# A change to a kernel

A Trainium2 kernel in Tile. Each change is traced through the code before it is run; then its result is given, and at the end why.

## The inputs

From the reference program:

~~~python
D_MODEL = 1024
BATCH = 1
SEQ = 128
DEPTH = 2
DEC_BATCH = 1
DEC_SEQ = 512
PAST_LEN = 128
GRID_W = 64
N_EVEN = (DEPTH + 1) // 2
N_ODD = DEPTH // 2
N_MOD = 9
EPS = 1e-6
D_FF = 2816
ROPE_BASE = 10000.0
RET_HEADS = 4
RET_DK = 64
RET_DV = 128
RET_CHUNK = 128
SGU_GROUPS = 4
SGU_CH = 128
SGU_CHUNK = 128
DIFF_HEADS = 8
DIFF_DH = 64
Q_BLOCK = 128
EVEN_IN = 2 * RET_HEADS * RET_DK + 2 * RET_HEADS * RET_DV + 2 * SGU_GROUPS * SGU_CH
EVEN_MIX = RET_HEADS * RET_DV + SGU_GROUPS * SGU_CH
ODD_IN = 3 * DIFF_HEADS * 2 * DIFF_DH
ODD_MIX = DIFF_HEADS * 2 * DIFF_DH
kernel_name = "hybrid_diffusion_retention_sgu_diffattn_step"
_drawn_inputs = setup_inputs
def setup_inputs(seed: int = 0) -> dict:
    key = jax.random.key(seed)
    ks = jax.random.split(key, 24)
    def nrm(k, shape, s):
        return jax.random.normal(k, shape, jnp.float32) * s
    p = 1.0 - 2.0 ** (-5.0 - jnp.arange(RET_HEADS, dtype=jnp.float32))
    base_logit = jnp.log(p) - jnp.log1p(-p)
    return {
        'x_prompt': nrm(ks[0], (BATCH, SEQ, D_MODEL), 1.0),
        'x_sample': nrm(ks[1], (DEC_BATCH, DEC_SEQ, D_MODEL), 1.0),
        'state_ret_fwd': nrm(ks[2], (DEC_BATCH, N_EVEN, RET_HEADS, RET_DK, RET_DV), 0.5),
        'state_ret_bwd': nrm(ks[3], (DEC_BATCH, N_EVEN, RET_HEADS, RET_DK, RET_DV), 0.5),
        'cache_k': nrm(ks[4], (DEC_BATCH, N_ODD, PAST_LEN, DIFF_HEADS, 2 * DIFF_DH), 1.0),
        'cache_v': nrm(ks[5], (DEC_BATCH, N_ODD, PAST_LEN, DIFF_HEADS, 2 * DIFF_DH), 1.0),
        'c': nrm(ks[6], (DEC_BATCH, D_MODEL), 1.0),
        'c_ctx': nrm(ks[7], (D_MODEL,), 1.0),
        'ada_w': nrm(ks[8], (DEPTH, D_MODEL, N_MOD * D_MODEL), 0.5 * D_MODEL ** -0.5),
        'ada_b': nrm(ks[9], (DEPTH, N_MOD * D_MODEL), 0.02),
        'norm_g': 1.0 + nrm(ks[10], (DEPTH, 3, D_MODEL), 0.02),
        'ffn_w_in': nrm(ks[11], (DEPTH, 2, D_MODEL, 2 * D_FF), D_MODEL ** -0.5),
        'ffn_w_out': nrm(ks[12], (DEPTH, 2, D_FF, D_MODEL), D_FF ** -0.5),
        'even_w_in': nrm(ks[13], (N_EVEN, D_MODEL, EVEN_IN), D_MODEL ** -0.5),
        'even_w_out': nrm(ks[14], (N_EVEN, EVEN_MIX, D_MODEL), EVEN_MIX ** -0.5),
        'ret_decay_fwd': base_logit + nrm(ks[15], (N_EVEN, RET_HEADS), 0.1),
        'ret_decay_bwd': base_logit + nrm(ks[16], (N_EVEN, RET_HEADS), 0.1),
        'sgu_w': nrm(ks[17], (N_EVEN, SGU_GROUPS, SGU_CHUNK, SGU_CHUNK), SGU_CHUNK ** -0.5),
        'sgu_b': 1.0 + nrm(ks[18], (N_EVEN, SGU_GROUPS, SGU_CHUNK), 0.1),
        'odd_w_in': nrm(ks[19], (N_ODD, D_MODEL, ODD_IN), D_MODEL ** -0.5),
        'odd_w_out': nrm(ks[20], (N_ODD, ODD_MIX, D_MODEL), ODD_MIX ** -0.5),
        'diff_lambda': nrm(ks[21], (N_ODD, 4, DIFF_DH), 0.1),
        'diff_subln': 1.0 + nrm(ks[22], (N_ODD, 2 * DIFF_DH), 0.02),
        'final_norm': 1.0 + nrm(ks[23], (D_MODEL,), 0.02),
    }
def setup_inputs(seed=0):
    import zlib
    import numpy as np
    out = dict(_drawn_inputs(seed))
    spreads = {}
    factors = {'state_ret_fwd': 40.871,
     'state_ret_bwd': 44.795,
     'sgu_b': 4.042,
     'diff_subln': 31.442,
     'final_norm': 8.299}
    for name, (base, spread) in spreads.items():
        noise = np.random.default_rng([zlib.crc32(name.encode()), seed]).standard_normal(out[name].shape)
        drawn = base * np.exp(spread * noise) if base else spread * noise
        out[name] = __import__('jax').numpy.asarray(drawn.astype(out[name].dtype))
    for name, factor in factors.items():
        out[name] = (out[name] * factor).astype(out[name].dtype)
    return out
~~~

## The kernel

This version passes the check below. Parts that the changes do not touch are left out, as marked.

~~~python
import math
from contextlib import ExitStack
import numpy as np
import concourse.bass as bass
import concourse.tile as tile
from concourse import mybir
from concourse._compat import with_exitstack
F32 = mybir.dt.float32
F32R = mybir.dt.float32r
I32 = mybir.dt.int32
AF = mybir.ActivationFunctionType
ALU = mybir.AluOpType
AX = mybir.AxisListType
PSUM = bass.MemoryType.PSUM
P = 128
D = 1024
KD = D // P
TL = 512
TP = 128
T = TL + TP
DFF = 2816
KF = DFF // P
NMOD = 9
EPS = 1e-6
CHUNKS = (6, 8, 8)
HALVES = ((0, 256), (256, 640))
SEGS = (((0, 256, 0),), ((256, 512, 0), (512, 640, 1)))
NS, NT = 38, 8
MANUAL = False
OORD = (0, 1, 8, 2, 9, 3, 4, 10, 5, 6, 11, 7)
LAMBDA_INIT = 0.8 - 0.6 * math.exp(-0.3)
C_ID, C_ONE, C_COS, C_SIN = 0, 128, 256, 768
C_N = 1280
PHASES = ((0, 0), (0, 1), (0, 2), (1, 0), (1, 1), (1, 2))
R_DPOS, R_DNEG, R_MGE, R_MLE, R_QF, R_QB, R_KF, R_KB = 0, 128, 256, 384, 512, 640, 768, 769
R_N = 770
@with_exitstack
def trunk_kernel(
    ctx: ExitStack,
    tc: tile.TileContext,
    xT: bass.AP,
    condT: bass.AP,
    ada_w: bass.AP,
    ada_b: bass.AP,
    norm_g: bass.AP,
    fnorm: bass.AP,
    w_fin: bass.AP,
# ... lines 48 to 56 left out
    sgub: bass.AP,
    ckT: bass.AP,
    cv: bass.AP,
    lamp: bass.AP,
    subln: bass.AP,
    consts: bass.AP,
    rconsts: bass.AP,
    yT: bass.AP,
    o_rf: bass.AP,
    o_rb: bass.AP,
    o_ck: bass.AP,
    o_cv: bass.AP,
):
    nc = tc.nc
    V, S, PE = nc.vector, nc.scalar, nc.tensor
    cp = ctx.enter_context(tc.tile_pool(name="cp", bufs=1))
    wp = ctx.enter_context(tc.tile_pool(name="wp", bufs=1))
    ap_ = ctx.enter_context(tc.tile_pool(name="ap", bufs=1))
    tp = ctx.enter_context(tc.tile_pool(name="tp", bufs=1))
    pp = ctx.enter_context(tc.tile_pool(name="pp", bufs=1, space=PSUM))
    if MANUAL:
        ctx.enter_context(tc.manual_schedule())
    def sbig(name, dt=F32):
        return ap_.tile([P, T], dt, tag="s", bufs=NS, name=name)
    def stmp(name, dt=F32):
        return tp.tile([P, T], dt, tag="t", bufs=NT, name=name)
    def tiny(shape, name, dt=F32):
        return tp.tile(shape, dt, tag="y", bufs=40, name=name)
    def sml(shape, name, dt=F32):
        return tp.tile(shape, dt, tag="c", bufs=4, name=name)
    def psm(name):
        return pp.tile([P, 512], F32, tag="b", bufs=8, name=name)
    bgs = []
    def tick():
        for e in list(bgs):
            e[1] -= 1
            if e[1] < 0:
                step(e)
    def step(e):
        try:
            w = next(e[0])
            e[1] = w or 0
        except StopIteration:
            if e in bgs:
                bgs.remove(e)
    def spawn(gen, wait=0):
        e = [gen, wait]
        bgs.append(e)
        return e
    def finish(e):
        while e in bgs:
            step(e)
    def finish_all():
        while bgs:
            finish(bgs[0])
    cond_sb = cp.tile([P, KD, 2], F32, name="cond_sb")
    nc.scalar.dma_start(out=cond_sb, in_=condT)
    x = [cp.tile([P, T], F32, name=f"x{k}") for k in range(KD)]
    for k in range(KD):
        nc.scalar.dma_start(out=x[k], in_=xT[:, k, :])
    adab = cp.tile([P, 2, NMOD * KD], F32, name="adab")
    nc.gpsimd.dma_start(out=adab, in_=ada_b)
    ng = cp.tile([P, 7, KD], F32, name="ng")
    nc.gpsimd.dma_start(out=ng[:, 0:6, :], in_=norm_g)
    nc.gpsimd.dma_start(out=ng[:, 6, :], in_=fnorm)
    cst = cp.tile([P, C_N], F32, name="cst")
    nc.gpsimd.dma_start(out=cst[:, 0:256], in_=consts[:, 0:256])
    ident = cst[:, C_ID:C_ID + P]
    ones = cst[:, C_ONE:C_ONE + P]
    cosT = cst[:, C_COS:C_COS + TL]
    sinT = cst[:, C_SIN:C_SIN + TL]
    sc = cp.tile([P, KD, 32], F32, name="sc")
    V.memset(sc, 0.0)
    S.activation(out=sc[:, :, 0:2], in_=cond_sb, func=AF.Silu)
    mod = cp.tile([P, 2, NMOD * KD, 2], F32, name="mod")
    coefA = cp.tile([P, 6, KD, 2], F32, name="coefA")
# ... lines 133 to 147 left out
    def ada_groups(l, mods):
        return [("ada", l, m * 4 + j) for m in mods for j in range(4)]
    def ffn_order(l, s):
        r, b = [], 0
        for ci, n in enumerate(CHUNKS):
            r += [("fin", l, s, g) for g in range(b, b + n)]
            r += [("fout", l, s, ci, g) for g in range(4)]
            b += n
        return r
    def weave(ws, ads, start):
        r = list(ws[:start])
        for w in ws[start:]:
            if ads:
                r.append(ads.pop(0))
            r.append(w)
        return r + ads
# ... lines 164 to 171 left out
    raw, pcs = {}, {}
    nord = len(order)
    def emit_load():
        j = st["ld"]
        st["ld"] += 1
        k = order[j]
        t = wp.tile([P, KD * 256], F32, tag="raw", bufs=2, name=f"raw{j}")
        if k[0] == "ada":
            nc.sync.dma_start(out=t, in_=ada_w[k[1], k[2]])
        else:
            a, n = wtab[k]
            nc.sync.dma_start(out=t[:, :n * 256], in_=a[:, :n * 256])
        raw[j] = t
    def load_to(j):
        while st["ld"] <= min(j, nord - 1):
            emit_load()
    def split_piece():
# ... lines 189 to 196 left out
        hi = wp.tile([P, 4, 256], F32R, tag="whi", bufs=5, name=f"whi{j}_{h}")
        lo = wp.tile([P, 4, 256], F32R, tag="wlo", bufs=5, name=f"wlo{j}_{h}")
        hf = hi.rearrange("p k m -> p (k m)")[:, :n * 256]
        lf = lo.rearrange("p k m -> p (k m)")[:, :n * 256]
        t = raw[j][:, h * n * 256:(h + 1) * n * 256]
        S.activation(out=hf, in_=t, func=AF.Copy)
        V.tensor_tensor(out=lf, in0=t, in1=hf.bitcast(F32), op=ALU.subtract)
# ... lines 204 to 211 left out
    class Wt:
        def __init__(self, j):
            self.j = j
        def get(self, k):
            n = wtab[order[self.j]][1] // 2
            h = k // n
            while (self.j, h) not in pcs:
                assert len(pcs) < 5
                split_piece()
            hi, lo, _ = pcs[self.j, h]
            return hi[:, k - h * n, :], lo[:, k - h * n, :]
        def done(self):
            pcs.pop((self.j, 0))
            pcs.pop((self.j, 1))
            dead.add(self.j)
    dead = set()
    def splits(nxt):
        for h in range(2):
            yield 3
            while nxt < nord and nxt not in dead and (nxt, h) not in pcs:
                if len(pcs) < 5:
                    split_piece()
                else:
                    yield 0
    adae = [None]
    def next_group(key):
        while order[st["i"]][0] == "ada":
            if adae[0] is not None:
                finish(adae[0])
            adae[0] = spawn(ada(order[st["i"]]))
            step(adae[0])
        j = st["i"]
        assert order[j] == key, (order[j], key)
        st["i"] += 1
        load_to(j + 2)
        nx = j + 1
        while nx < nord and order[nx][0] == "ada":
            nx += 1
        spawn(splits(nx), 1)
        return Wt(j)
    def ada(key):
        j = st["i"]
        st["i"] += 1
        load_to(j + 1)
        t = raw.pop(j).rearrange("p (k m) -> p k m", k=KD)
        l, g = key[1], key[2]
        ps = psm(f"adaps{l}_{g}")
        for k in range(KD):
            j = k % 4
            PE.matmul(ps[32 * j:32 * j + 32, 0:256], sc[:, k, :], t[:, k, :],
                      start=(k < 4), stop=(k >= 4))
        c = sml([P, 256], f"adac{l}_{g}")
        V.tensor_copy(out=c, in_=ps[:, 0:256])
        yield 3
        for m in range(2):
            PE.transpose(ps[:, 256 + m * P:256 + (m + 1) * P], c[:, m * P:(m + 1) * P], ident)
        yield 1
        r = tiny([P, 2, 2], f"adar{l}_{g}")
        V.tensor_reduce(out=r, in_=ps[:, 256:512].rearrange("p (m j c) -> p m c j", m=2, j=4)[:, :, 0:2, :],
                        axis=AX.X, op=ALU.add)
        mv = mod[:, l, 2 * g:2 * g + 2, :]
        V.tensor_tensor(out=mv, in0=r, in1=adab[:, l, 2 * g:2 * g + 2].unsqueeze(2).broadcast_to([P, 2, 2]), op=ALU.add)
        md, off = (2 * g) // KD, (2 * g) % KD
        if md in (1, 4, 7):
            n = l * 3 + md // 3
            V.scalar_tensor_tensor(
                out=coefA[:, n, off:off + 2, :], in0=mv, scalar=1.0,
                in1=ng[:, n, off:off + 2].unsqueeze(2).broadcast_to([P, 2, 2]), op0=ALU.add, op1=ALU.mult)
        if md in (2, 8):
            V.tensor_scalar(out=mv, in0=mv, scalar1=0.5, scalar2=None, op0=ALU.mult)
    def rsqrt(out, m, n, name):
        h = tiny([P, n], name + "h")
        V.tensor_scalar(out=h, in0=m, scalar1=-0.5, scalar2=None, op0=ALU.mult)
        y = tiny([P, n], name + "y", I32)
        V.tensor_scalar(out=y, in0=m.bitcast(I32), scalar1=-0.5, scalar2=float(0x5F3759DF), op0=ALU.mult, op1=ALU.add)
        y = y.bitcast(F32)
        for it in range(3):
            a = tiny([P, n], f"{name}a{it}")
            o = out if it == 2 else tiny([P, n], f"{name}o{it}")
            if n <= 3:
# ... lines 292 to 294 left out
                for i in range(n):
                    c = slice(i, i + 1)
                    V.scalar_tensor_tensor(out=o[:, c], in0=a[:, c], scalar=1.5, in1=y[:, c], op0=ALU.add, op1=ALU.mult)
            else:
                V.tensor_tensor(out=a, in0=y, in1=y, op=ALU.mult)
                V.tensor_tensor(out=a, in0=a, in1=h, op=ALU.mult)
                V.scalar_tensor_tensor(out=o, in0=a, scalar=1.5, in1=y, op0=ALU.add, op1=ALU.mult)
            y = o
            yield 1
    def split(src, name):
        hi, lo = sbig(name + "h", F32R), sbig(name + "l", F32R)
        S.activation(out=hi, in_=src, func=AF.Copy)
        V.tensor_tensor(out=lo, in0=src, in1=hi.bitcast(F32), op=ALU.subtract)
        return hi, lo
    nacc = {}
    def norm_acc(i, hf, k):
        t0, t1 = HALVES[hf]
        n = t1 - t0
        if (i, hf) not in nacc:
            acc = stmp(f"nq{i}{hf}")
            nacc[i, hf] = acc
            S.activation(out=acc[:, :n], in_=x[k][:, t0:t1], func=AF.Square)
        else:
            acc = nacc[i, hf]
            q = stmp(f"nq{i}{hf}{k}")
            S.activation(out=q[:, :n], in_=x[k][:, t0:t1], func=AF.Square)
            V.tensor_tensor(out=acc[:, :n], in0=acc[:, :n], in1=q[:, :n], op=ALU.add)
# ... lines 322 to 327 left out
        ps = psm(name + "p")
# ... lines 329 to 331 left out
        V.tensor_scalar(out=m, in0=ps[:, 0:nb], scalar1=1.0 / D, scalar2=EPS, op0=ALU.mult, op1=ALU.add)
# ... lines 333 to 341 left out
    def new_h(name):
        return [(sbig(f"{name}h{k}", F32R), sbig(f"{name}l{k}", F32R)) for k in range(KD)]
# ... lines 344 to 350 left out
        hi, lo = hs[i][k]
# ... lines 352 to 381 left out
    def need_h(i, hf, k):
        while prod[i, hf] <= k:
            step(chains[i, hf])
    def mm3(o, W, mcol, k, act, hf, start, stop):
        t0, t1 = HALVES[hf]
        o = o[:, 0:t1 - t0]
        ahi, alo = act
        wh, wl = W.get(k)
        wh = wh[:, mcol * P:(mcol + 1) * P]
        wl = wl[:, mcol * P:(mcol + 1) * P]
        PE.matmul(o, wh, ahi[:, t0:t1], start=start, stop=False)
        PE.matmul(o, wh, alo[:, t0:t1], start=False, stop=False)
        PE.matmul(o, wl, ahi[:, t0:t1], start=False, stop=stop)
        tick()
    def mm_fm(o, W, mcol, acts, hf, ks=None):
        ks = list(range(len(acts))) if ks is None else ks
        for i, k in enumerate(ks):
            mm3(o, W, mcol, k, acts[k], hf, i == 0, i == len(ks) - 1)
    def first_pair(i, keys, names):
        Ws = [next_group(keys[0])]
        h = hs[i]
        ps = {}
        for hf in range(2):
            if hf == 0:
                for a in range(2):
                    for j in range(2):
                        ps[a, j, 0] = psm(f"{names[a]}{j}0")
                for k in range(KD):
                    need_h(i, 0, k)
                    for a in range(2):
                        if a == 1 and k == 0:
                            Ws.append(next_group(keys[1]))
                        for j in range(2):
                            mm3(ps[a, j, 0], Ws[a], j, k, h[k], 0, k == 0, k == KD - 1)
                yield ps, 0
            else:
                for a in range(2):
                    for j in range(2):
                        ps[a, j, 1] = psm(f"{names[a]}{j}1")
                    for k in range(KD):
                        need_h(i, 1, k)
                        for j in range(2):
                            mm3(ps[a, j, 1], Ws[a], j, k, h[k], 1, k == 0, k == KD - 1)
                    Ws[a].done()
                    yield ps, 1 + a
    def mm_tm(out, W, acts, tb):
        for k in range(KD):
            ahi, alo = acts[k]
            wh, wl = W.get(k)
            a0, a1 = ahi[:, tb * P:(tb + 1) * P], alo[:, tb * P:(tb + 1) * P]
            PE.matmul(out, a0, wh, start=(k == 0), stop=False)
            PE.matmul(out, a1, wh, start=False, stop=False)
            PE.matmul(out, a0, wl, start=False, stop=(k == KD - 1))
            tick()
    def x_update(ps, m, l, gmod, hf):
        t0 = HALVES[hf][0]
        for a, b, c in SEGS[hf]:
            V.scalar_tensor_tensor(out=x[m][:, a:b], in0=ps[:, a - t0:b - t0],
                                   scalar=mod[:, l, gmod * KD + m, c:c + 1], in1=x[m][:, a:b],
                                   op0=ALU.mult, op1=ALU.add)
    def out_proj(keys, acts, l, gmod, nxt, ks=None):
        for gi, key in enumerate(keys):
            W = next_group(key)
            nm = "op" + "_".join(str(v) for v in key[1:])
            last = nxt is not None and gi == 3
            seq = [(j, hf) for hf in range(2) for j in range(2)] if last else [(j, hf) for j in range(2) for hf in range(2)]
            for j, hf in seq:
                ps = psm(f"{nm}_{j}{hf}")
                mm_fm(ps, W, j, acts, hf, ks)
                x_update(ps, 2 * gi + j, l, gmod, hf)
                if nxt is not None:
                    norm_acc(nxt, hf, 2 * gi + j)
                if (j, hf) == seq[-1]:
                    W.done()
                if last and j == 1:
                    chains[nxt, hf] = spawn(norm_chain(nxt, hf, 3 if hf == 0 else 6))
    def ffn(i, l, s, nxt):
        base = 0
        for ci, n in enumerate(CHUNKS):
            acts = []
            def start_g(g):
                nm = f"a{l}{s}{g}"
                return [sbig(nm + "h", F32R), sbig(nm + "l", F32R), stmp(nm + "s")]
            def fin_half(e, pg, pu, hf):
                ahi, alo, sg = e
                t0, t1 = HALVES[hf]
                S.activation(out=sg[:, t0:t1], in_=pg[:, :t1 - t0], func=AF.Silu)
                V.tensor_tensor(out=sg[:, t0:t1], in0=sg[:, t0:t1], in1=pu[:, :t1 - t0], op=ALU.mult)
                if hf == 1:
                    S.activation(out=ahi, in_=sg, func=AF.Copy)
                    V.tensor_tensor(out=alo, in0=sg, in1=ahi.bitcast(F32), op=ALU.subtract)
            g0 = base
            if base == 0:
                es = [start_g(0), start_g(1)]
                for ps, stg in first_pair(i, [("fin", l, s, 0), ("fin", l, s, 1)], [f"pf{l}{s}{a}" for a in range(2)]):
                    for a in ((0, 1) if stg == 0 else (stg - 1,)):
                        fin_half(es[a], ps[a, 0, min(stg, 1)], ps[a, 1, min(stg, 1)], min(stg, 1))
                acts += [e[:2] for e in es]
                g0 = 2
            for g in range(g0, base + n):
                W = next_group(("fin", l, s, g))
# ... lines 483 to 485 left out
                for j in range(2):
                    ps = [psm(f"p{'gu'[j]}{l}{s}{g}{hf}") for hf in range(2)]
                    for hf in range(2):
                        mm_fm(ps[hf], W, j, h, hf)
                        t0, t1 = HALVES[hf]
                        if j == 0:
                            S.activation(out=sg[:, t0:t1], in_=ps[hf][:, :t1 - t0], func=AF.Silu)
                        else:
                            V.tensor_tensor(out=sg[:, t0:t1], in0=sg[:, t0:t1], in1=ps[hf][:, :t1 - t0], op=ALU.mult)
                W.done()
                S.activation(out=ahi, in_=sg, func=AF.Copy)
                V.tensor_tensor(out=alo, in0=sg, in1=ahi.bitcast(F32), op=ALU.subtract)
                acts.append(e[:2])
            lastf = nxt if ci == len(CHUNKS) - 1 else None
            if i == 0 and ci == 1:
                spawn(even_tables())
            out_proj([("fout", l, s, ci, g) for g in range(4)], acts, l, 2 if s == 0 else 8, lastf)
            base += n
    def rope(dst, src, name):
        sw = stmp(name + "w")
        V.stream_shuffle(out=sw[:, :TL], in_=src[:, :TL], mask=[(i + 16) % 32 for i in range(32)])
        V.tensor_tensor(out=sw[:, :TL], in0=sw[:, :TL], in1=sinT, op=ALU.mult)
        V.tensor_tensor(out=dst[:, :TL], in0=src[:, :TL], in1=cosT, op=ALU.mult)
        V.tensor_tensor(out=dst[:, :TL], in0=dst[:, :TL], in1=sw[:, :TL], op=ALU.add)
    def evac(dst, ps, hf, func=AF.Copy, scale=1.0):
        t0, t1 = HALVES[hf]
        S.activation(out=dst[:, t0:t1], in_=ps[:, :t1 - t0], func=func, scale=scale)
    def proj_fm(key, h, name, dsts, func=(AF.Copy, AF.Copy), scale=(1.0, 1.0), after=None):
        W = next_group(key)
        for j in range(2):
            for hf in range(2):
                ps = psm(f"{name}{j}{hf}")
                mm_fm(ps, W, j, h, hf)
                evac(dsts[j], ps, hf, func[j], scale[j])
            if j == 1:
                W.done()
            if after is not None:
                after(j)
    def proj_tm(key, h, name, func, after=None):
        W = next_group(key)
        r = [sbig(f"{name}{j}") for j in range(2)]
        for tb0 in (0, 2, 4):
            ps = psm(f"{name}p{tb0}")
            nb = min(2, 5 - tb0)
            for i in range(nb):
                mm_tm(ps[:, i * 256:(i + 1) * 256], W, h, tb0 + i)
            for j in range(2):
                S.activation(out=r[j][:, tb0 * P:(tb0 + nb) * P].rearrange("p (b c) -> p b c", c=P),
                             in_=ps[:, :nb * 256].rearrange("p (b j c) -> p b j c", j=2, c=P)[:, :, j, :], func=func)
        W.done()
        return r
    def transpose5(src, name):
        pa, pb = psm(name + "a"), psm(name + "b")
        for n in range(5):
            PE.transpose((pa if n < 4 else pb)[:, (n % 4) * P:(n % 4 + 1) * P], src[:, n * P:(n + 1) * P], ident)
        return ((pa[:, 0:512], 0, 512, 4), (pb[:, 0:P], 512, 640, 1))
    def rms_blocks(t, name, rows=None):
        sq = stmp(name + "q")
        S.activation(out=sq, in_=t, func=AF.Square)
        m = tiny([P, 5], name + "m")
        V.tensor_reduce(out=m, in_=sq.rearrange("p (n c) -> p n c", n=5), axis=AX.X, op=ALU.add)
        V.tensor_scalar(out=m, in0=m, scalar1=1.0 / P, scalar2=EPS, op0=ALU.mult, op1=ALU.add)
        r = tiny([P, 5], name + "r")
        yield 1
        yield from rsqrt(r, m, 5, name)
        for n in range(5):
            c = slice(n * P, (n + 1) * P)
            if rows is None:
                V.tensor_scalar(out=t[:, c], in0=t[:, c], scalar1=r[:, n:n + 1], scalar2=None, op0=ALU.mult)
            else:
                V.scalar_tensor_tensor(out=t[:, c], in0=t[:, c], scalar=r[:, n:n + 1], in1=rows, op0=ALU.mult, op1=ALU.mult)
    tabs = []
    def even_tables():
        nc.gpsimd.dma_start(out=cst[:, 256:], in_=consts[:, 256:])
        rc = [sbig("rc0"), sbig("rc1")]
        nc.gpsimd.dma_start(out=rc[0], in_=rconsts[:, 0:640])
        nc.gpsimd.dma_start(out=rc[1][:, 0:R_N - 640], in_=rconsts[:, 640:R_N])
        dq = tiny([P, 12], "dq")
        nc.gpsimd.dma_start(out=dq, in_=dec)
        z = tiny([P, 12], "dz")
        nd = tiny([P, 12], "dn")
        yield 8
        V.tensor_scalar(out=nd, in0=dq, scalar1=-1.0, scalar2=None, op0=ALU.mult)
        V.tensor_tensor(out=nd, in0=nd, in1=dq, op=ALU.min)
        S.activation(out=z, in_=nd, func=AF.Exp)
        yield 2
        s2 = tiny([P, 12], "ds2")
        V.tensor_scalar(out=s2, in0=z, scalar1=2.0, scalar2=None, op0=ALU.add)
        V.reciprocal(out=s2, in_=s2)
        s1 = cp.tile([P, 12], F32, name="ds1")
        V.tensor_tensor(out=s1, in0=z, in1=s2, op=ALU.mult)
        V.tensor_tensor(out=s2, in0=s1, in1=s1, op=ALU.mult)
        acc = tiny([P, 12], "dacc")
        V.tensor_scalar(out=acc, in0=s2, scalar1=1.0 / 19, scalar2=1.0 / 17, op0=ALU.mult, op1=ALU.add)
        for c in (15, 13, 11, 9, 7, 5, 3, 1):
            V.tensor_tensor(out=acc, in0=acc, in1=s2, op=ALU.mult)
            V.tensor_scalar(out=acc, in0=acc, scalar1=1.0 / c, scalar2=None, op0=ALU.add)
            yield 0
        V.tensor_tensor(out=acc, in0=acc, in1=s1, op=ALU.mult)
        V.tensor_scalar(out=dq, in0=dq, scalar1=0.0, scalar2=None, op0=ALU.min)
        lg = cp.tile([P, 12], F32, name="lg")
        V.scalar_tensor_tensor(out=lg, in0=acc, scalar=-2.0, in1=dq, op0=ALU.mult, op1=ALU.add)
        DT = sbig("DT")
        for h in range(4):
            a = stmp(f"dta{h}")
            S.activation(out=a[:, 0:P], in_=rc[0][:, R_DPOS:R_DPOS + P], func=AF.Exp, scale=lg[:, h:h + 1])
            S.activation(out=a[:, P:2 * P], in_=rc[0][:, R_DNEG:R_DNEG + P], func=AF.Exp, scale=lg[:, 4 + h:5 + h])
            V.tensor_tensor(out=a[:, 0:2 * P], in0=a[:, 0:2 * P], in1=rc[0][:, R_MGE:R_MGE + 2 * P], op=ALU.mult)
            V.tensor_tensor(out=DT[:, h * P:(h + 1) * P], in0=a[:, 0:P], in1=a[:, P:2 * P], op=ALU.add)
            yield 1
        QD = sbig("QD")
        for t in range(2):
            S.activation(out=QD[:, (2 * t) * P:(2 * t + 1) * P], in_=rc[0][:, R_QF:R_QF + P], func=AF.Exp,
                         scale=lg[:, 8 + t:9 + t])
            S.activation(out=QD[:, (2 * t + 1) * P:(2 * t + 2) * P], in_=rc[1][:, R_QB - 640:R_QB - 640 + P],
                         func=AF.Exp, scale=lg[:, 10 + t:11 + t])
        kd = cp.tile([P, 8], F32, name="kd")
        S.activation(out=kd[:, 0:4], in_=lg[:, 0:4], func=AF.Exp, scale=rc[1][:, R_KF - 640:R_KF - 639])
        S.activation(out=kd[:, 4:8], in_=lg[:, 4:8], func=AF.Exp, scale=rc[1][:, R_KB - 640:R_KB - 639])
        cd = cp.tile([P, 4], F32, name="cd")
        S.activation(out=cd, in_=lg[:, 8:12], func=AF.Exp, scale=128.0)
        tabs.extend([DT, QD, kd, cd])
    def even_mixer(i, nxt):
        DT, QD, kd, cd = tabs
        qT, kT = [None] * 2, [None] * 2
        qr = [stmp(f"qr{t}") for t in range(2)]
        kr = [stmp(f"kr{t}") for t in range(2)]
        for ps, stg in first_pair(i, [("ein", 0), ("ein", 1)], ["eq", "ek"]):
            hf = min(stg, 1)
            for a in ((0, 1) if stg == 0 else (stg - 1,)):
                for j in range(2):
                    evac((qr, kr)[a][j], ps[a, j, hf], hf, scale=(0.125, 1.0)[a])
        h = hs[i]
        for raw_, dst, nm in ((qr, qT, "q"), (kr, kT, "k")):
            for t in range(2):
                d = sbig(f"{nm}T{t}")
                rope(d, raw_[t], f"{nm}ro{t}")
                V.tensor_copy(out=d[:, TL:T], in_=raw_[t][:, TL:T])
                dst[t] = d
        v = proj_tm(("ein", 2), h, "ev0", AF.Copy)
        on = [sbig(f"on{n}") for n in range(4)]
        def ret_pair(t):
            ktp = transpose5(kT[t], f"ktp{t}")
            kdec = []
            for d in range(2):
                kk = sbig(f"kd{t}{d}")
                for src, c0, c1, nn in ktp:
                    kb = kd[:, 4 * d + 2 * t:4 * d + 2 * t + 2].unsqueeze(1).unsqueeze(3).broadcast_to([P, nn, 2, 64])
                    V.tensor_tensor(out=kk[:, c0:c1].rearrange("p (n h d) -> p n h d", h=2, d=64),
                                    in0=src.rearrange("p (n h d) -> p n h d", h=2, d=64), in1=kb, op=ALU.mult)
                kdec.append(kk)
                yield 1
            qd = []
            for d in range(2):
                qq = sbig(f"qd{t}{d}")
                tb = QD[:, (2 * t + d) * P:(2 * t + d + 1) * P].unsqueeze(1).broadcast_to([P, 4, P])
                V.tensor_tensor(out=qq[:, :TL].rearrange("p (n c) -> p n c", n=4),
                                in0=qT[t][:, :TL].rearrange("p (n c) -> p n c", n=4), in1=tb, op=ALU.mult)
                qd.append(qq)
                yield 1
            Ss = []
            sls = (list(range(4)), [3, 2, 1, 0])
            for d, s0 in enumerate((s0f, s0b)):
                Sd = sbig(f"S{t}{d}")
                Ss.append(Sd)
                n0 = sls[d][0]
                nc.gpsimd.dma_start(out=Sd[:, n0 * P:(n0 + 1) * P], in_=s0[:, t, :])
            for i_ in range(4):
                for d in range(2):
# ... lines 655 to 657 left out
                    for j in range(2):
                        PE.matmul(up[:, j * P:(j + 1) * P], kdec[d][:, n * P:(n + 1) * P],
                                  v[2 * t + j][:, n * P:(n + 1) * P], start=True, stop=True)
                    yield 2
                    for j in range(2):
                        rows = slice(64 * j, 64 * j + 64)
                        if i_ < 3:
                            V.scalar_tensor_tensor(
                                out=Sd[rows, sl[i_ + 1] * P:(sl[i_ + 1] + 1) * P],
                                in0=Sd[rows, n * P:(n + 1) * P], scalar=cd[rows, 2 * d + t:2 * d + t + 1],
                                in1=up[rows, j * P:(j + 1) * P], op0=ALU.mult, op1=ALU.add)
                        else:
                            V.tensor_copy(out=Sd[rows, 4 * P:5 * P], in_=up[rows, j * P:(j + 1) * P])
            for d in range(2):
                nc.gpsimd.dma_start(out=(o_rf, o_rb)[d][:, t, :], in_=Ss[d][:, 4 * P:5 * P])
            for n in range(5):
                cs = slice(n * P, (n + 1) * P)
# ... lines 675 to 695 left out
        def ret_all():
            yield 2
            yield from ret_pair(0)
            yield from ret_pair(1)
# ... lines 700 to 706 left out
        def vn_all():
            for g in range(4):
                yield from rms_blocks(vs[g], f"vn{g}")
        vne = spawn(vn_all())
        acts = [None] * 8
        def sgu(g, gu):
# ... lines 713 to 724 left out
            yield 1
            acts[4 + g] = split(t, f"sgo{g}")
        def gate(g, gg):
            for src, c0, c1, nn in transpose5(on[g], f"ot{g}"):
                V.tensor_tensor(out=gg[:, c0:c1], in0=gg[:, c0:c1], in1=src, op=ALU.mult)
            yield 1
            acts[g] = split(gg, f"reo{g}")
        for gp in range(2):
            gu = [stmp(f"gu{2 * gp + j}") for j in range(2)]
            if gp == 0:
                def after(j, gu=gu):
                    if j == 1:
                        finish(vne)
                    if j == 1:
                        for q in range(2):
                            spawn(sgu(q, gu[q]), 3 * q)
            else:
                def after(j, gu=gu):
                    spawn(sgu(2 + j, gu[j]))
            proj_fm(("ein", 6 + gp), h, f"eu{gp}", gu, (AF.Gelu_apprx_tanh,) * 2, after=after)
        finish(ret)
        for gp in range(2):
            gg = [stmp(f"gg{2 * gp + j}") for j in range(2)]
            proj_fm(("ein", 8 + gp), h, f"eg{gp}", gg, (AF.Silu,) * 2,
                    after=lambda j, gp=gp, gg=gg: spawn(gate(2 * gp + j, gg[j])))
        finish_all()
        out_proj([("eout", g) for g in range(4)], acts, 0, 5, nxt, [4, 5, 6, 7, 0, 1, 2, 3])
    def odd_mixer(i, nxt):
        lpt = stmp("lpt")[:, 0:256]
        nc.gpsimd.dma_start(out=lpt, in_=lamp)
        sl_ = cp.tile([P, P], F32, name="subln_sb")
        nc.gpsimd.dma_start(out=sl_, in_=subln)
        V.tensor_scalar(out=sl_, in0=sl_, scalar1=1.0 - LAMBDA_INIT, scalar2=None, op0=ALU.mult)
        pr = stmp("lpr")[:, 0:128].rearrange("p (a d) -> p a d", a=2)
        l4 = lpt.rearrange("p (a b d) -> p a b d", a=2, b=2)
        V.tensor_tensor(out=pr, in0=l4[:, :, 0, :], in1=l4[:, :, 1, :], op=ALU.mult)
        ls = tiny([P, 2], "lsum")
        V.tensor_reduce(out=ls, in_=pr, axis=AX.X, op=ALU.add)
        S.activation(out=ls, in_=ls, func=AF.Exp)
        nlam = cp.tile([P, 1], F32, name="nlam")
        V.scalar_tensor_tensor(out=nlam, in0=ls[:, 1:2], scalar=-LAMBDA_INIT, in1=ls[:, 0:1], op0=ALU.add, op1=ALU.subtract)
        outs = [None] * 8
        vv = {}
        def do_v(gp):
            r = proj_tm(("oin", 8 + gp), hs[i], f"ov{gp}", AF.Copy)
            for j in range(2):
                vv[2 * gp + j] = r[j]
                nc.gpsimd.dma_start(out=o_cv[:, (2 * gp + j) * P:(2 * gp + j + 1) * P], in_=r[j][:, TL:T])
        ready = {}
        def prep(hd, qr, kr):
            q, k = stmp(f"oqq{hd}"), stmp(f"okk{hd}")
            nc.gpsimd.dma_start(out=k[:, TL:T], in_=ckT[:, hd, :])
            cvt = sml([P, 2 * P], f"ocv{hd}")
            nc.gpsimd.dma_start(out=cvt[:, 0:P], in_=cv[:, hd * P:(hd + 1) * P])
            rope(q, qr, f"oqo{hd}")
            V.tensor_copy(out=q[:, TL:T], in_=qr[:, TL:T])
            qh = split(q, f"oqs{hd}")
            yield 1
            kt = psm(f"okt{hd}")
            PE.transpose(kt[:, 0:P], kr[:, TL:T], ident)
            ko = sml([P, 2 * P], f"oko_{hd}")
            S.copy(out=ko[:, 0:P], in_=kt[:, 0:P])
            nc.gpsimd.dma_start(out=o_ck[:, hd * P:(hd + 1) * P], in_=ko[:, 0:P])
            kp = sml([P, 2 * P], f"okp{hd}", F32R)
            S.activation(out=kp[:, 0:P], in_=kr[:, TL:T], func=AF.Copy)
            V.tensor_tensor(out=kp[:, P:2 * P], in0=kr[:, TL:T], in1=kp[:, 0:P].bitcast(F32), op=ALU.subtract)
            yield 1
            rope(k, kr, f"oko{hd}")
            kh = split(k, f"oks{hd}")
            ready[hd] = (qh, kh, kp, cvt)
        def scores(hd, qb):
            qh, kh, kp, cvt = ready[hd]
            qs = slice(qb * P, (qb + 1) * P)
            nk = T if qb < 4 else P
            nm = f"{hd}{qb}"
            ni = 2 if qb < 4 else 1
            mx = tiny([P, 2, 2], "amx" + nm)
            sm = tiny([P, 2, 2], "asm" + nm)
            nmx = tiny([P, 2], "anm" + nm)
            s2 = tiny([P, 2], "as2" + nm)
            pj = []
            sps = []
            for j in range(2):
                rows = slice(64 * j, 64 * j + 64)
                sps.append([psm(f"as{nm}{j}{a}") for a in range(ni)])
                for a in range(ni):
                    if qb < 4:
                        ks = slice(a * 320, (a + 1) * 320)
                        o, k0, k1 = sps[j][a][:, 0:320], kh[0][rows, ks], kh[1][rows, ks]
                    else:
                        o, k0, k1 = sps[j][a][:, 0:P], kp[rows, 0:P], kp[rows, P:2 * P]
                    PE.matmul(o, qh[0][rows, qs], k0, start=True, stop=False)
                    PE.matmul(o, qh[0][rows, qs], k1, start=False, stop=False)
                    PE.matmul(o, qh[1][rows, qs], k0, start=False, stop=True)
                    V.tensor_reduce(out=mx[:, j, a:a + 1], in_=o, axis=AX.X, op=ALU.max, negate=True)
                if ni == 2:
                    V.tensor_tensor(out=nmx[:, j:j + 1], in0=mx[:, j, 0:1], in1=mx[:, j, 1:2], op=ALU.min)
                    b = nmx[:, j:j + 1]
                else:
                    b = mx[:, j, 0:1]
                p_ = stmp(f"ap{nm}{j}")
                for a in range(ni):
                    w = 320 if qb < 4 else P
                    S.activation(out=p_[:, a * 320:a * 320 + w], in_=sps[j][a][:, 0:w], func=AF.Exp, bias=b,
                                 accum_out=(sm[:, j, a:a + 1] if ni == 2 else s2[:, j:j + 1]))
                pj.append(p_)
                if j == 0:
                    yield 0
            if ni == 2:
                V.tensor_tensor(out=s2, in0=sm[:, :, 0], in1=sm[:, :, 1], op=ALU.add)
            rs = tiny([P, 2], "ars" + nm)
            V.reciprocal(out=rs, in_=s2)
            lr = tiny([P, 1], "alr" + nm)
            V.scalar_tensor_tensor(out=lr, in0=s2[:, 0:1], scalar=rs[:, 1:2], in1=nlam, op0=ALU.mult, op1=ALU.mult)
            a = pj[1]
            V.scalar_tensor_tensor(out=a[:, :nk], in0=a[:, :nk], scalar=lr, in1=pj[0][:, :nk], op0=ALU.mult, op1=ALU.add)
            sres[hd, qb] = (a, rs)
        sres = {}
        def av(hd, qb, on):
            cvt = ready[hd][3]
            a, rs = sres.pop((hd, qb))
            nm = f"{hd}{qb}"
            nb = 5 if qb < 4 else 1
            ta, tb = psm("ata" + nm), psm("atb" + nm)
            aT = stmp("aaT" + nm)
            for b in range(nb):
                PE.transpose((ta if b < 4 else tb)[:, (b % 4) * P:(b % 4 + 1) * P], a[:, b * P:(b + 1) * P], ident)
            w = min(nb, 4) * P
            S.copy(out=aT[:, 0:w], in_=ta[:, 0:w])
            if nb == 5:
                S.copy(out=aT[:, 512:640], in_=tb[:, 0:P])
            yield 2
            op = tb[:, P:2 * P]
            for b in range(nb):
                if qb == 4:
                    val = vv[hd][:, TL:T]
                elif b < 4:
                    val = vv[hd][:, b * P:(b + 1) * P]
                else:
                    val = cvt[:, 0:P]
                PE.matmul(op, aT[:, b * P:(b + 1) * P], val, start=(b == 0), stop=(b == nb - 1))
            S.activation(out=on[:, qb * P:(qb + 1) * P], in_=op, func=AF.Copy, scale=rs[:, 0:1])
        def attn(hd):
            on = sbig(f"aon{hd}")
            for qb in range(6):
                if qb < 5:
                    yield from scores(hd, qb)
                    yield 2
                if qb > 0:
                    yield from av(hd, qb - 1, on)
                    yield 1
            spawn(fin(hd, on))
        def fin(hd, on):
            yield 2
            yield from rms_blocks(on, f"ao{hd}", sl_)
            yield 3
            of = stmp(f"aof{hd}")
            hi, lo = sbig(f"oo{hd}h", F32R), sbig(f"oo{hd}l", F32R)
            for src, c0, c1, nn in transpose5(on, f"aot{hd}"):
                S.copy(out=of[:, c0:c1], in_=src)
            yield 2
            S.activation(out=hi, in_=of, func=AF.Copy)
            V.tensor_tensor(out=lo, in0=of, in1=hi.bitcast(F32), op=ALU.subtract)
            outs[hd] = (hi, lo)
        qr = [stmp(f"oqr{n}") for n in range(2)]
        kr = [stmp(f"okr{n}") for n in range(2)]
        for ps, stg in first_pair(i, [("oin", 0), ("oin", 1)], ["oq0", "oq1"]):
            hf = min(stg, 1)
            for a in ((0, 1) if stg == 0 else (stg - 1,)):
                evac(qr[a], ps[a, 0, hf], hf, scale=0.125)
                evac(kr[a], ps[a, 1, hf], hf)
            if stg == 1:
                p0 = spawn(prep(0, qr[0], kr[0]))
        finish(p0)
        p1 = spawn(prep(1, qr[1], kr[1]), 8)
        done = [0]
        def attn_all():
            for hd in range(8):
                while hd not in ready or hd not in vv:
                    yield 0
                yield from attn(hd)
                done[0] = hd + 1
        at = None
        for key in OORD[2:]:
            if key >= 8:
                do_v(key - 8)
            else:
                while at is not None and done[0] < key - 2:
                    step(at)
                q_, k_ = stmp(f"oqr{key}"), stmp(f"okr{key}")
                proj_fm(("oin", key), hs[i], f"oq{key}", [q_, k_], scale=(0.125, 1.0))
                spawn(prep(key, q_, k_))
            if at is None:
                finish(p1)
                at = spawn(attn_all())
        while 7 not in ready:
            tick()
        finish_all()
        acts = outs
        out_proj([("oout", g) for g in range(4)], acts, 1, 5, nxt)
    for hf in range(2):
        for k in range(KD):
            norm_acc(0, hf, k)
    load_to(1)
    hs[0] = new_h("H0")
    rg = [norm_rstd(0, 0), norm_rstd(0, 1)]
    for g in range(4):
        for q in range(2):
            for _ in ada(order[st["i"]]):
                pass
        if g == 0:
            for r in rg:
                for _ in r:
                    pass
        if g < 3:
            for k in (2 * g, 2 * g + 1):
                norm_apply(0, 0, k)
    def rest0(hf):
        for k in range(6 if hf == 0 else 0, KD):
            norm_apply(0, hf, k)
            prod[0, hf] = k + 1
            yield 1
    prod[0, 0], prod[0, 1] = 6, 0
    chains[0, 0] = spawn(rest0(0))
    chains[0, 1] = spawn(rest0(1), 4)
    for i, (l, s) in enumerate(PHASES):
        if s == 1:
            (even_mixer if l == 0 else odd_mixer)(i, i + 1)
        else:
            ffn(i, l, s // 2, i + 1)
    finish_all()
_F = np.float32
def _const_tables():
# ... lines 958 to 960 left out
    cst[:, C_ONE:C_ONE + P] = 1.0
    t = np.arange(TL)
    row, col = (t // 64).astype(_F), (t % 64).astype(_F)
    freq = (_F(10000.0) ** (-np.arange(16, dtype=_F) / _F(16))).astype(_F)
    for q in range(P):
        r = q % 32
        pos = row if (q // 32) % 2 == 0 else col
        ang = (pos * freq[r % 16]).astype(_F).astype(np.float64)
        cst[q, C_COS:C_COS + TL] = np.cos(ang)
        cst[q, C_SIN:C_SIN + TL] = (-np.sin(ang) if r < 16 else np.sin(ang))
    rc = np.zeros((P, R_N), _F)
    k, q = p[:, None], p[None, :]
# ... lines 973 to 981 left out
def _pack(w, cols, ks):
    a = w[ks][:, cols]
    return a.reshape(len(ks) // P, P, len(cols)).transpose(1, 0, 2).reshape(P, -1)
def kernel(**inp):
    import concourse.bacc as _bacc
    from concourse.bass_utils import run_bass_kernel_spmd as _run
    I = {k: np.asarray(v) for k, v in inp.items()}
    ar = np.arange
    tr = lambda a: a.reshape(-1, KD, P).transpose(2, 1, 0)
    A = {}
# ... lines 992 to 1032 left out
    outs = [("yT", (P, KD, T)), ("o_rf", (P, 2, P)), ("o_rb", (P, 2, P)), ("o_ck", (P, D)), ("o_cv", (P, D))]
    nc = _bacc.Bacc("TRN2", target_bir_lowering=False, num_devices=1)
    arrays, args = {}, []
    for n, a in A.items():
        a = np.ascontiguousarray(a)
        arrays["in_" + n] = a
        args.append(nc.dram_tensor("in_" + n, a.shape, mybir.dt.from_np(a.dtype), kind="ExternalInput").ap())
    for n, s in outs:
        args.append(nc.dram_tensor("out_" + n, s, F32, kind="ExternalOutput").ap())
# ... lines 1042 to 1049 left out
~~~

## The check

Each version is built for the chip and then run in the instruction-level simulator with its race detector on. The run must end, and the outputs must be finite and agree with the reference within bounds. A version can fail by a data race, a semaphore race, a deadlock, NaN or inf, wrong values, a read of memory that it has not written, or a refusal by the build. The simulator fills memory that was never written with NaN and refuses most reads of bytes that still belong to an earlier tile. Tile gives a tile its slot at its first write; tiles of one tag take their slots in the order in which the code first writes them, while other ready work may be reordered; a deadlock over slots is found when the kernel is built. The race detector takes semaphore waits and drains, with what follows from them, as order. Queue order serves between TensorE's matmuls and transposes, except in the row-tile case below; on another engine it does not order a compute instruction's write after an earlier compute instruction's read, whatever the distance. It also counts as data races, when nothing orders them, two engines on one PSUM bank and 32-partition quadrant, reads included; two matmuls from different row tiles of one tiling mode into one bank and quadrant; and two Pool instructions in which different Q7 cores both read or both write the same 16 partitions, the cores being counted from each operand's start partition. A wait on an engine's compute instruction covers its earlier compute instructions. Most reads of SBUF or PSUM bytes last written under another tensor's name are refused, padding included.

## Change 1, to the kernel above

~~~diff
--- before.py
+++ after.py
@@ -26,7 +26,7 @@
 HALVES = ((0, 256), (256, 640))
 SEGS = (((0, 256, 0),), ((256, 512, 0), (512, 640, 1)))
 NS, NT = 38, 8
-MANUAL = False
+MANUAL = True
 OORD = (0, 1, 8, 2, 9, 3, 4, 10, 5, 6, 11, 7)
 LAMBDA_INIT = 0.8 - 0.6 * math.exp(-0.3)
 C_ID, C_ONE, C_COS, C_SIN = 0, 128, 256, 768
~~~

### Trace

1. The diff has one hunk. `MANUAL = False` becomes `MANUAL = True`, so `ctx.enter_context(tc.manual_schedule())` now runs after the five pools open. No tile, tag, shape, bank, index or operand changes. What may change is the order in which the build places instructions, and with it when each slot of tags `raw`, `whi`, `wlo`, `s`, `t`, `y`, `c` and `b` is taken and freed.

2. Does the arithmetic change? Every instruction and operand is the same, and dependencies still come from tile accesses. Values, written bytes and operand legality are therefore as before. Semaphores are still generated: the kernel has no `wait_ge` or `then_inc` to rely on. The name `manual_schedule` suggests hand-chosen order, not hand-written waits; the Trainium skill does not say. Races and wrong values are not supported by a printed line.

3. What can order change? With the free scheduler, a first write that lacks a slot may be passed by other ready work, and that work frees the slot. With traced order kept, a first write can go only when an earlier traced instruction, or one on another queue, frees the slot. The question for each tag is whether the code order ever has more live tiles than `bufs`.

4. Tag `raw`, `bufs=2`, at the start. `load_to(1)` loads raw0 and raw1. The eight startup calls of `ada` take j = 0..7, each with `load_to(j + 1)`, and each pops its raw tile and issues its matmuls at once. The last one loads raw8. Live afterwards: raw8 only.

5. First `next_group` from `first_pair`, assuming j = 8 is the first weight group. `load_to(j + 2)` calls `emit_load` for raw9 and raw10. Raw8 has not been split: `splits` is spawned only by `next_group`, and `W.get(0)` calls `split_piece` only after this return. So raw8, raw9 and raw10 are three live tiles on two slots in the traced order. Raw10's load stands before the ACT and Vector instructions that read raw8.

6. Is that a cycle? The load is on `nc.sync`, whose only printed traffic is weight loads. If order is kept per engine, the sync queue waits, ACT and Vector split raw8, and the load proceeds. If order is kept across all engines as traced, the slot can be freed only by an instruction placed after the one that needs it, and no progress is possible. The printed lines do not decide which of the two holds.

7. A middle trip: at a later `next_group(j)`, `splits(nx)` was spawned by the preceding group and normally split both halves during its ticks. Then raw j is free before raw j+2 is loaded. With an ada group between, its matmuls are issued by `step(adae[0])` first. This closes for the steady state; the startup is the exception.

8. Tag `s`, 38 slots, in `odd_mixer` around `do_v(3)`. Per head, `attn` takes about 4 + 4·9 + 5 = 45 ticks, and the projections from head 2 to 6 give about 240, so five heads are done. Live: 16 of H, ten of `oo`, one `aon`, four for head 5, one `vv`, four for head 6, two new `ov`: 38. The traced order fits with no spare. If attention lagged one head, `oks6` would be beyond the limit, and its writes on ACT and Vector would stand ahead of the releases.

9. Tag `t`, 8 slots. `prep` first step holds `oqr`, `okr`, `okk`, `oqo..w`, `oqq`: five. Attention holds two or three, and `fin` holds `aof` over a `yield 2`. Five, two and one make eight. By tick counts, prep of head 3 and `aof` of head 1 meet near tick 105, where attention holds two. This is at the limit, not shown to exceed it.

10. Tag `b`, eight banks: `first_pair` holds four at once and evacuates after the yield; scores hold two per j, `av` two, projection one, `transpose5` two. Tag `whi`: `assert len(pcs) < 5` and `if len(pcs) < 5` bound it. These close.

11. Left out are `split_piece`, `norm_chain`, `sgu`, `ret_pair` and the order table in part.

12. Weighing: values and races are unaffected, so the choice is between a pass and a slot deadlock. The first exposure is raw10 traced before raw8's readers, followed by `s` and `t` with no slack. The forecast is that keeping the traced order removes the reordering these pools lean on, and the build finds a slot deadlock; a per-engine order would let it pass.

Verdict before the run: it deadlocks (chance of passing: 42 in 100).

### Result

The version deadlocked.

~~~text
DeadlockException: Deadlock detected!
Tile raw195_17974 (needed by I-17975, InstDMACopy from kernel.py::183) is waiting for a slot of tag 'raw' of pool 'wp' (bufs=2); all of that tag's slots are held by raw193_17198, raw194_17524.
Tile oko_2_17567 (needed by I-17568, InstTensorCopy from kernel.py::786) is waiting for a slot of tag 'c' of pool 'tp' (bufs=4); all of that tag's slots are held by ocv0_16945, ocv1_17060, ocv2_17547, okp1_17087.
If the tiles on a line above must be live at the same time, raise bufs= for their tag or give some of them another tag.
  line 1042, in kernel: with tile.TileContext(nc, schedule_with_timeline_sim=True) as tc:
~~~

## Trying a fix

Kept order has too few slots in tag `c`, which the trace did not count. The second line of the message has `oko_2` waiting while `ocv0`, `ocv1`, `ocv2` and `okp1` hold all four. `prep` loads `cvt` for each head, long before its use, and the last read of `ocv0` is in `av(0, 3)`. By ticks `scores(0, 4)` ends at 33, when `prep(2)` starts, `oko_2` comes at 35 and `av(0, 3)` at 36 to 39: the slot is freed later in the kept order. `raw195`, waiting on `raw193` and `raw194`, likely follows from the stalled copies. `MANUAL = True` set it off. A repair must stop waiting heads holding `cvt`. `on[:, TL:T]` is unused until `av(hd, 4)`, after the last read of the cached block, so it can carry that block. More or larger buffers would press SBUF, near 206 KiB by the printed tiles.

~~~diff
--- before.py
+++ after.py
@@ -775,6 +775,4 @@
             q, k = stmp(f"oqq{hd}"), stmp(f"okk{hd}")
             nc.gpsimd.dma_start(out=k[:, TL:T], in_=ckT[:, hd, :])
-            cvt = sml([P, 2 * P], f"ocv{hd}")
-            nc.gpsimd.dma_start(out=cvt[:, 0:P], in_=cv[:, hd * P:(hd + 1) * P])
             rope(q, qr, f"oqo{hd}")
             V.tensor_copy(out=q[:, TL:T], in_=qr[:, TL:T])
@@ -792,7 +790,7 @@
             rope(k, kr, f"oko{hd}")
             kh = split(k, f"oks{hd}")
-            ready[hd] = (qh, kh, kp, cvt)
+            ready[hd] = (qh, kh, kp)
         def scores(hd, qb):
-            qh, kh, kp, cvt = ready[hd]
+            qh, kh, kp = ready[hd]
             qs = slice(qb * P, (qb + 1) * P)
             nk = T if qb < 4 else P
@@ -842,5 +840,4 @@
         sres = {}
         def av(hd, qb, on):
-            cvt = ready[hd][3]
             a, rs = sres.pop((hd, qb))
             nm = f"{hd}{qb}"
@@ -862,9 +859,10 @@
                     val = vv[hd][:, b * P:(b + 1) * P]
                 else:
-                    val = cvt[:, 0:P]
+                    val = on[:, TL:T]
                 PE.matmul(op, aT[:, b * P:(b + 1) * P], val, start=(b == 0), stop=(b == nb - 1))
             S.activation(out=on[:, qb * P:(qb + 1) * P], in_=op, func=AF.Copy, scale=rs[:, 0:1])
         def attn(hd):
             on = sbig(f"aon{hd}")
+            nc.gpsimd.dma_start(out=on[:, TL:T], in_=cv[:, hd * P:(hd + 1) * P])
             for qb in range(6):
                 if qb < 5:
~~~

Tag `c` then carries at most two `kp` and one `ko`: three. No space is added. `aon` takes its `s` slot about eleven ticks earlier, just after the previous head's `oqs`, `oks` and `ov` tiles are free. By ticks `s` reaches 36 of 38 near head 6 and `t` reaches 7 of 8 near head 5, so a second shortage that the first one hid is the main risk, along with the left-out `norm_chain`. Chance of passing: 72 in 100.

The patched version passed the check.

The run confirms that `c` at four slots and `raw` at two suffice once `cvt` is gone, and that no hidden shortage in `s` or `t` stops the build; the tick counts themselves were not measured, and the patched version was not run on a chip. The sentence "A repair must stop waiting heads holding `cvt`" is too strict: the message also names more `bufs` or another tag. The patch cures the fault and keeps `MANUAL = True`. It gives up loading the `cv` block in `prep`, ahead of a head's attention.

## Why change 1 failed

The deciding rule is in the stated check: a tile gets its slot at its first write, and a deadlock over slots is found at the build. Kept order adds that such a write may not wait for a read whose data comes from later work on the same engine. Here the blocked ScalarE copy stands ahead of the `S.copy` into `aT` that leads to that read. With `MANUAL = False`, ready attention work could go first.

On a chip. The build stops while the instructions are being ordered, so no program exists and nothing reaches a chip.

The trace in hindsight. The predicted outcome was right, but its first cause was wrong. Tag `c` appears in step 1 and is never counted.

Step 12 is false: "The first exposure is raw10". The patched version passes with the startup lines unchanged. Also false there: "a per-engine order would let it pass". ScalarE's order alone closes the cycle.

Step 7 is false in "the startup is the exception". Every later `first_pair` calls its second `next_group` two ticks after its first, before `splits`, spawned with a wait of 1 and then yielding 3, can split the second group. A third `raw` load is again traced ahead of that group's readers, and the patched version passes with it.

Step 5's three tiles on two slots assumed j = 8 from a partly unseen order table. Under step 6's per-engine branch they are no fault, and `raw` kept `bufs=2` in the patched version.

Step 8's 45 ticks and 240 recount correctly, but its 38 tiles do not: the two new `ov` are first written at tick 256, after the last read of `oks5`. Step 9's meeting does not either: `prep(3)` holds its five at tick 105, but `aof` of head 1 is first written at 107, when only `okr` and `okk` of those five are still needed in traced order. The patched version passed with `s` and `t` at 38 and 8.

To carry over. When a change fixes a kernel's instruction order, count every pool tag, small ones included, at each new first write, and ask whether the last use that frees a slot needs work queued behind that write on the same engine or DMA queue, directly or through other writes that are themselves waiting for a slot.
